# A change to a kernel

A Trainium2 kernel in Tile for eight cores. Each change is traced through the code before it is run; then its result is given, and at the end why.

## The inputs

From the reference program:

~~~python
D_MODEL = 1024
BATCH = 1
SEQ = 512
DEPTH = 2
CHUNK = 64
N_MIXERS = 2
N_SB_LAYERS = (DEPTH + 1) // 2
N_RG_LAYERS = DEPTH // 2
SB_HEADS = 16
SB_HEAD_DIM = D_MODEL // SB_HEADS
Q_BLOCK = 128
RG_WIDTH = D_MODEL
RG_BLOCKS = 16
RG_BLOCK_DIM = RG_WIDTH // RG_BLOCKS
RG_CONV = 4
RG_C = 8.0
D_FF = 4 * D_MODEL
EPS = 1e-6
kernel_name = 'hybrid_stickbreak_rglru_encoder'
_drawn_inputs = setup_float32
def setup_float32(seed: int = 0) -> dict:
    key = jax.random.key(0)
    ks = jax.random.split(key, 20)
    f32 = jnp.float32
    res_scale = (2.0 * DEPTH) ** -0.5
    x = jax.random.normal(ks[0], (BATCH, SEQ, D_MODEL), f32)
    norm_mix = 1.0 + 0.02 * jax.random.normal(ks[1], (DEPTH, D_MODEL), f32)
    norm_mlp = 1.0 + 0.02 * jax.random.normal(ks[2], (DEPTH, D_MODEL), f32)
    mlp_w1 = jax.random.normal(ks[3], (DEPTH, D_MODEL, D_FF), f32) * D_MODEL ** -0.5
    mlp_w2 = jax.random.normal(ks[4], (DEPTH, D_FF, D_MODEL), f32) * (D_FF ** -0.5 * res_scale)
    sb_w_qkv = jax.random.normal(ks[5], (N_SB_LAYERS, D_MODEL, 3 * D_MODEL), f32) * D_MODEL ** -0.5
    sb_w_o = jax.random.normal(ks[6], (N_SB_LAYERS, D_MODEL, D_MODEL), f32) * (D_MODEL ** -0.5 * res_scale)
    rg_w_in = jax.random.normal(ks[7], (N_RG_LAYERS, D_MODEL, 2 * RG_WIDTH), f32) * D_MODEL ** -0.5
    rg_conv_w = jax.random.normal(ks[8], (N_RG_LAYERS, RG_CONV, RG_WIDTH), f32) * RG_CONV ** -0.5
    rg_conv_b = 0.01 * jax.random.normal(ks[9], (N_RG_LAYERS, RG_WIDTH), f32)
    rg_w_a = jax.random.normal(ks[10], (N_RG_LAYERS, RG_BLOCKS, RG_BLOCK_DIM, RG_BLOCK_DIM), f32) * RG_BLOCK_DIM ** -0.5
    rg_b_a = 0.01 * jax.random.normal(ks[11], (N_RG_LAYERS, RG_WIDTH), f32)
    rg_w_x = jax.random.normal(ks[12], (N_RG_LAYERS, RG_BLOCKS, RG_BLOCK_DIM, RG_BLOCK_DIM), f32) * RG_BLOCK_DIM ** -0.5
    rg_b_x = 0.01 * jax.random.normal(ks[13], (N_RG_LAYERS, RG_WIDTH), f32)
    u = jax.random.uniform(ks[14], (N_RG_LAYERS, RG_WIDTH), f32, 0.9, 0.999)
    s = u ** (1.0 / RG_C)
    rg_lambda = jnp.log(s) - jnp.log1p(-s)
    rg_w_o = jax.random.normal(ks[15], (N_RG_LAYERS, RG_WIDTH, D_MODEL), f32) * (RG_WIDTH ** -0.5 * res_scale)
    norm_final = 1.0 + 0.02 * jax.random.normal(ks[16], (D_MODEL,), f32)
    return {'x': x, 'norm_mix': norm_mix, 'norm_mlp': norm_mlp, 'mlp_w1': mlp_w1, 'mlp_w2': mlp_w2,
            'sb_w_qkv': sb_w_qkv, 'sb_w_o': sb_w_o, 'rg_w_in': rg_w_in, 'rg_conv_w': rg_conv_w,
            'rg_conv_b': rg_conv_b, 'rg_w_a': rg_w_a, 'rg_b_a': rg_b_a, 'rg_w_x': rg_w_x,
            'rg_b_x': rg_b_x, 'rg_lambda': rg_lambda, 'rg_w_o': rg_w_o, 'norm_final': norm_final}
def setup_float32(seed=0):
    import zlib
    import numpy as np
    out = dict(_drawn_inputs(seed))
    spreads = {}
    factors = {'norm_mix': 4.687,
     'norm_mlp': 3.514,
     'rg_conv_b': 13.136,
     'rg_b_a': 64.0,
     'rg_b_x': 51.19,
     'norm_final': 8.1}
    for name, (base, spread) in spreads.items():
        noise = np.random.default_rng([zlib.crc32(name.encode()), seed]).standard_normal(out[name].shape)
        drawn = base * np.exp(spread * noise) if base else spread * noise
        out[name] = __import__('jax').numpy.asarray(drawn.astype(out[name].dtype))
    for name, factor in factors.items():
        out[name] = (out[name] * factor).astype(out[name].dtype)
    return out
def setup_inputs():
    return {k: jnp.asarray(v).astype(jnp.bfloat16) for k, v in setup_float32(0).items()}
~~~

## The kernel

This version passes the check below. Parts that the changes do not touch are left out, as marked.

~~~python
# ... lines 1 to 5 stand in the diff
AF = mybir.ActivationFunctionType
OP = mybir.AluOpType
EIGHT = ("core_a", "core_b", "hbm")
D = 1024
C = 128
NCH = 4
# ... lines 12 to 18 stand in the diff
        "norm_mlp": (None, EIGHT),
        "mlp_w1": (None, None, EIGHT),
        "mlp_w2": (None, EIGHT, None),
        "sb_w_o": (None, None, EIGHT),
        "rg_conv_w": (None, None, EIGHT),
        "rg_conv_b": (None, EIGHT),
        "rg_w_a": (None, EIGHT, None, None),
        "rg_b_a": (None, EIGHT),
        "rg_w_x": (None, EIGHT, None, None),
        "rg_b_x": (None, EIGHT),
        "rg_lambda": (None, EIGHT),
        "rg_w_o": (None, None, EIGHT),
    }
class Slot:
    def __init__(self, kind):
        self.kind, self.idx, self.users, self.left, self.end = kind, None, [], 0, 0.0
class Op:
    def __init__(self, eng, dur, fn, deps, use, chunk, lat, tail):
        self.eng, self.dur, self.fn, self.deps, self.use = eng, dur, fn, deps, use
# ... lines 38 to 44 stand in the diff
    def __call__(self, eng, dur, fn, deps=(), use=(), lat=0.0, tail=0.0):
        o = Op(eng, dur, fn, [d for d in deps if d is not None], list(use), self.chunk, lat, tail)
        for s in o.use:
            s.users.append(o)
        self.ops.append(o)
        return o
    def at(self, t):
        o = Op(None, 0.0, None, [], [], 0, 0.0, 0.0)
        o.finish = t
        return o
    def plan(self):
        for o in self.ops:
            live = [d for d in o.deps if d.finish is None]
            o.wait = len(live)
            for d in live:
                d.succ.append(o)
            o.ready = max([d.finish for d in o.deps if d.finish is not None], default=0.0)
# ... lines 62 to 68 stand in the diff
        pipe = 0.0
        order = []
        while len(order) < len(self.ops):
            best = None
            for e in engines:
# ... lines 74 to 79 stand in the diff
                            need[s.kind] = need.get(s.kind, 0) + 1
                    ok = True
                    for kind, n in need.items():
                        if len(self.slots[kind]) < n:
                            ok = False
                            break
                        t = max(t, sorted(self.slots[kind])[n - 1][0])
                    if not ok:
                        continue
                    key = (t, -(o.level - self.bias * o.chunk))
                    if cand is None or key < cand[0]:
                        cand = (key, o, t)
                if cand is not None and (best is None or cand[2] < best[2]):
                    best = cand
            _, o, t = best
            e = o.eng
            for s in o.use:
                if s.idx is None:
                    have = sorted(self.slots[s.kind])
                    s.idx = have[0][1]
# ... lines 100 to 106 stand in the diff
                o.finish = t + o.dur + o.tail
            pool[e].remove(o)
            order.append(o)
            for s in o.use:
                s.left -= 1
                s.end = max(s.end, o.finish)
                if s.left == 0:
                    self.slots[s.kind].append((s.end + self.HOP, s.idx))
            for n in o.succ:
                n.wait -= 1
                n.ready = max(n.ready, o.finish + (0.0 if n.eng == e else self.HOP))
                if n.wait == 0:
                    pool[n.eng].append(n)
        self.span = max(o.finish for o in order)
        return sorted(order, key=lambda o: o.start)
def kernel(tc, ins, outs):
    nc = tc.nc
    V, S, P, T = nc.vector, nc.scalar, nc.gpsimd, nc.tensor
    S.preload_act_table_set("natural_log_exp_and_others")
    out = outs[0][0]
    x_in = ins["x"][0]
    pid = nc.sync.partition_id()
    own = bass.ds(pid * C, C)
    with (
        tc.sbuf_pool(name="w", bufs=1) as wp,
# ... lines 132 to 134 left out
    ):
        warm = wp.tile([128, 512], BF, name="warm")
        P.memset(warm[:], 0.0)
        ident = wp.tile([128, 128], BF, name="ident")
        negtri = wp.tile([128, 128], BF, name="negtri")
        maskT = wp.tile([128, 128], BF, name="maskT")
        negone = wp.tile([128, 128], BF, name="negone")
        onesb = wp.tile([128, 128], BF, name="onesb")
        onesd = wp.tile([128, 128], BF, name="onesd")
        blk = wp.tile([128, 128], F32, name="blk")
        epst = wp.tile([128, 1], F32, name="epst")
        V.memset(onesb[:], 1.0)
        V.memset(negone[:], -1.0)
        V.memset(onesd[:], 1.0 / (16 * D))
        V.memset(epst[:], EPS)
        P.affine_select(ident[:], onesb[:], pattern=[[1, 128]], compare_op=OP.is_equal,
                        fill=0.0, base=0, channel_multiplier=-1)
        P.affine_select(negtri[:], negone[:], pattern=[[-1, 128]], compare_op=OP.is_gt,
                        fill=0.0, base=0, channel_multiplier=1)
# ... lines 154 to 207 stand in the diff
        g0f = wp.tile([128, 8], F32, name="g0f")
# ... lines 209 to 215 stand in the diff
            return [ap.tile(shape, dt, name=f"{name}{c}") for c in range(n)]
        qp = per_chunk("qp", [128, 2, 128], BF)
        kT = per_chunk("kT", [128, 128], BF)
        vv = per_chunk("vv", [128, 128], BF)
        osd = per_chunk("osd", [128, 128], BF)
        og = per_chunk("og", [128, 8, 128], BF)
        x1 = per_chunk("x1", [128, 128], F32)
        x2 = x1
        x3 = per_chunk("x3", [128, 128], F32)
        pay = [per_chunk(f"pay{i}", [128, 128], BF) for i in range(3)]
# ... lines 226 to 232 left out
        xcb = ap.tile([128, 3 + NCH * C], F32, name="xcb")
        V.memset(xcb[:, 0:3], 0.0)
# ... lines 235 to 239 left out
        fsd = per_chunk("fsd", [128, 128], BF)
        fg = per_chunk("fg", [128, 8, 128], BF)
        for c in range(NCH):
            P.memset(qp[c][:], 0.0)
        N_ATT, N_HT, N_U, N_YB, N_RG, N_SQ, N_SUM = 2, 2, 3, 2, 2, 2, 2
# ... lines 245 to 248 left out
        hTs = ring("hT", N_HT, [128, 8, 128], BF)
# ... lines 250 to 252 left out
        g_xc = ring("g_xc", N_RG, [128, 128], F32)
        g_xb = ring("g_xb", N_RG, [128, 128], BF)
        g_arg = ring("g_arg", N_RG, [128, 3, 128], F32)
        g_s = ring("g_s", N_RG, [128, 128], F32)
        g_a = g_xc
        g_m = ring("g_m", N_RG, [128, 128], F32)
        g_i = g_s
        sqs = ring("sq", N_SQ, [128, 128], BF)
        s_4 = ring("s_4", N_SUM, [128, 4, 128], BF)
        s_2 = ring("s_2", N_SUM, [128, 2, 128], F32)
        s_y = ring("s_y", N_SUM, [128, 128], F32)
        s_s = ring("s_s", N_SUM, [128, 2], F32)
        sqd = ap.tile([128, D], BF, name="sqd")
# ... lines 266 to 275 stand in the diff
            return 75.0 + rate * n
        def pe_ns(n):
            return 0.53 * n
        with tc.collective(replica_groups=[list(range(8))], shared_outs=shared, sems=n_sems) as cc:
            used = [0]
            def exchange(dst, src, deps, use=(), big=True, **kw):
                def go():
                    sem = cc.sems[used[0]]
                    used[0] += 1
                    inc = cc.remote_dma_broadcast_einops(dst, src(), remote_sem=sem, **kw)
                    cc.wait_inc(sem, inc, acquire=[dst])
                return op("G", 350.0, go, deps, use, lat=750.0 if big else 100.0)
# ... lines 288 to 294 stand in the diff
                m = op("T", pe_ns(128), lambda: T.matmul(banks[b.idx][:, 0:128], lhsT=onesb[:], rhs=sqs[sq.idx][:], start=True, stop=True), [q], [sq, b])
                k = op("V", v_ns(128), lambda: V.tensor_copy(sss[i][c][:], banks[b.idx][0:16, 0:128]), [m], [b])
                gs = exchange(ssg[i][c][:], lambda: sss[i][c][:], [k], big=False, repeat="R p f -> S (R p) f")
                return gx, gs
            qd, kd, vd = {}, {}, {}
            def s0(c):
                o1 = op("A", a_ns(1024), lambda: S.activation(sqd[:], xt[c][:], AF.Square, accum_out=rs0[c][:, 0:1]), [load_x[c]])
                o2 = op("A", a_ns(1), lambda: S.activation(rs0[c][:, 1:2], rs0[c][:, 0:1], AF.Ln, scale=1.0 / D, bias=epst[:]), [o1])
                o3 = op("A", a_ns(1), lambda: S.activation(rs0[c][:, 1:2], rs0[c][:, 1:2], AF.Exp, scale=-0.5), [o2])
                rb = Slot("bank")
                o4 = op("T", pe_ns(512), lambda: T.matmul(banks[rb.idx][:, 0:128], lhsT=rs0[c][:, 1:2].to_broadcast([128, 128]), rhs=identf[:], start=True, stop=True), [o3], [rb])
                o5 = op("A", a_ns(128), lambda: S.copy(rsB[2][c][:], banks[rb.idx][:, 0:128]), [o4], [rb])
                hT, b0, b1 = Slot("hT"), Slot("bank"), Slot("bank")
                ht = []
                for half, b in enumerate((b0, b1)):
                    def tr(half=half, b=b):
# ... lines 311 to 317 stand in the diff
                        for k in range(4):
                            ht.append(op("A", a_ns(128), lambda k=k, b=b: S.activation(hTs[hT.idx][:, 4 + k], banks[b.idx][:, k * 128:(k + 1) * 128], AF.Copy, scale=g0f[:, 4 + k:5 + k]), [t], [b, hT]))
                bq, bk, bv = Slot("bank"), Slot("bank"), Slot("bank")
                def proj(b, t):
                    for k in range(8):
                        T.matmul(banks[b.idx][:, 0:128], lhsT=wqkv[:, t, k], rhs=hTs[hT.idx][:, k], start=(k == 0), stop=(k == 7))
                def projv():
                    for k in range(8):
                        T.matmul(banks[bv.idx][:, 0:128], lhsT=hTs[hT.idx][:, k], rhs=wqkv[:, 2, k], start=(k == 0), stop=(k == 7))
                pq = op("T", pe_ns(1024), lambda: proj(bq, 0), ht + [load_qkv[0]], [hT, bq])
                pk = op("T", pe_ns(1024), lambda: proj(bk, 1), ht + [load_qkv[1]], [hT, bk])
                pv = op("T", pe_ns(1024), projv, ht + [load_qkv[2]], [hT, bv])
                qd[c] = []
                for h_ in range(2):
                    r = slice(h_ * 64, h_ * 64 + 64)
                    qd[c].append(op("V", v_ns(128), lambda r=r, h_=h_: V.scalar_tensor_tensor(qp[c][r, h_], banks[bq.idx][r, 0:128], 0.125, rsB[2][c][r], OP.mult, OP.mult), [pq, o5], [bq]))
                kd[c] = op("V", v_ns(128), lambda: V.tensor_tensor(kT[c][:], banks[bk.idx][:, 0:128], rsB[2][c][:], OP.mult), [pk, o5], [bk])
                vd[c] = op("A", a_ns(128), lambda: S.activation(vv[c][:], banks[bv.idx][:, 0:128], AF.Copy, scale=rs0[c][:, 1:2]), [pv, o3], [bv])
            def s1(c):
                zb = [Slot("bank") for _ in range(c // 2 + 1)]
                at = Slot("att")
                def z(kb, lo=0, hi=256):
                    return banks[zb[kb // 2].idx][:, (kb % 2) * 256 + lo:(kb % 2) * 256 + hi]
                def scores(g):
                    for kb in range(2 * g, min(2 * g + 2, c + 1)):
                        T.matmul(z(kb), lhsT=kT[kb][:], rhs=qp[c][:].rearrange("p h q -> p (h q)"), start=(kb % 2 == 0), stop=(kb < c), skip_group_check=True)
                        if kb == c:
                            for h_ in range(2):
                                T.matmul(z(c, h_ * 128, h_ * 128 + 128), lhsT=ident[:], rhs=maskT[:], start=False, stop=True, skip_group_check=True)
                zs, Ls, dep = [], [], None
                for g in range(len(zb)):
# ... lines 349 to 351 left out
                    zs.append(op("T", pe_ns(n + (256 if e == c + 1 else 0)), lambda g=g: scores(g), qd[c] + [kd[kb] for kb in range(2 * g, e)], [*zb, at] if g == 0 else [zb[g]]))
                    zall = lambda g=g, n=n: banks[zb[g].idx][:, 0:n].rearrange("p (b q) -> p b q", q=256)
                    m = op("V", v_ns(n), lambda s_=s_, zall=zall: V.tensor_scalar(a_z[at.idx][:, s_], zall(), 40.0, None, OP.min), [zs[g]], [zb[g], at])
                    e1 = op("A", a_ns(n), lambda s_=s_: S.activation(a_z[at.idx][:, s_], a_z[at.idx][:, s_], AF.Exp), [m], [at])
                    e2 = op("A", a_ns(n), lambda s_=s_: S.activation(a_z[at.idx][:, s_], a_z[at.idx][:, s_], AF.Ln, bias=1.0), [e1], [at])
                    lf = op("V", v_ns(n), lambda s_=s_, zall=zall: V.tensor_tensor(a_L[at.idx][:, s_], zall(), a_z[at.idx][:, s_], OP.max), [e2], [zb[g], at])
                    lb = op("G", 80.0 + 1.1 * n, lambda s_=s_: P.tensor_copy(a_b[at.idx][:, s_], a_L[at.idx][:, s_]), [lf], [at])
                    Ls.append((lf, lb))
                def tri(kb):
                    for k2 in range(kb, c + 1):
                        T.matmul(z(kb), lhsT=(negtri if k2 == kb else negone)[:], rhs=a_b[at.idx][:, k2], start=False, stop=(k2 == c), skip_group_check=True)
                po = Slot("bank")
                wd = []
                for g in reversed(range(len(zb))):
# ... lines 366 to 369 left out
                    tr = [op("T", pe_ns(256 * (c + 1 - kb)), lambda kb=kb: tri(kb), lbs + [Ls[g][0]], [zb[g], at]) for kb in range(2 * g, e)]
                    zall = lambda g=g, n=n: banks[zb[g].idx][:, 0:n].rearrange("p (b q) -> p b q", q=256)
                    t = op("V", v_ns(n), lambda s_=s_, zall=zall: V.tensor_tensor(a_z[at.idx][:, s_], zall(), a_L[at.idx][:, s_], OP.subtract), tr, [zb[g], at])
                    wd.append((g, op("A", a_ns(n), lambda s_=s_: S.activation(a_w[at.idx][:, s_], a_z[at.idx][:, s_], AF.Exp), [t], [at])))
                first = True
                pd = None
                for g, w in wd:
                    e = min(2 * g + 2, c + 1)
                    def pv(g=g, e=e, first=first):
                        for kb in range(2 * g, e):
                            T.matmul(banks[po.idx][:, 0:256], lhsT=vv[kb][:], rhs=a_w[at.idx][:, kb], start=(first and kb == 2 * g), stop=(g == 0 and kb == e - 1))
                    pd = op("T", pe_ns((e - 2 * g) * 256), pv, [w, pd] + [vd[kb] for kb in range(2 * g, e)], [at, po])
                    first = False
                d0 = op("A", a_ns(128), lambda: S.copy(osd[c][0:64, :], banks[po.idx][0:64, 0:128]), [pd], [po])
                d1 = op("V", v_ns(128), lambda: V.tensor_copy(osd[c][64:128, :], banks[po.idx][64:128, 128:256]), [pd], [po])
                return allgather(og[c][:], osd[c][:], [d0, d1])
            def s2(c, gd):
                b = Slot("bank")
                def mm():
# ... lines 389 to 395 stand in the diff
            def hidden(l, i, c, gx):
                b, u = Slot("bank"), Slot("u")
                ud = []
                for hf in range(2):
                    def mm(hf=hf):
                        for m in (2 * hf, 2 * hf + 1):
# ... lines 402 to 408 stand in the diff
                    ud.append(op("V", v_ns(256, 0.52), lambda rt=rt, ut=ut: V.tensor_tensor(ut(), rt(), rt(), OP.mult), [r], [u]))
                return u, ud
            def s3(c, gx):
                u, ud = hidden(0, 0, c, gx)
                yb = Slot("yb")
                ev = []
                for hf in range(2):
                    b = Slot("bank")
                    def mm(hf=hf, b=b):
                        for m in range(4):
# ... lines 419 to 425 stand in the diff
                    else:
                        ev.append(op("A", a_ns(256), lambda src=src: S.copy(ybs[yb.idx][:, 4:6], src()[:, 0:2]), [d], [b, yb]))
                        ev.append(op("V", v_ns(256), lambda src=src: V.tensor_copy(ybs[yb.idx][:, 6:8], src()[:, 2:4]), [d], [b, yb]))
                return exchange(yg[0][c][:], lambda: ybs[yb.idx][:], ev, [yb], rearrange="R p S f -> S p R f")
            def row_norm(i, c, power, gs):
                b = Slot("bank")
                m = op("T", pe_ns(128), lambda: T.matmul(banks[b.idx][:, 0:128], lhsT=onesd[:], rhs=ssg[i][c][:], start=True, stop=True), [gs], [b])
                l = op("A", a_ns(128), lambda: S.activation(rsB[i][c][:], banks[b.idx][:, 0:128], AF.Ln, bias=epst[:]), [m], [b])
                return op("A", a_ns(128), lambda: S.activation(rsB[i][c][:], rsB[i][c][:], AF.Exp, scale=power), [l])
            def sum8(src, s, deps):
                o1 = op("V", v_ns(512, 0.52), lambda: V.tensor_tensor(s_4[s.idx][:], src[:, 0:4], src[:, 4:8], OP.add), deps, [s])
                o2 = op("V", v_ns(256), lambda: V.tensor_tensor(s_2[s.idx][:], s_4[s.idx][:, 0:2], s_4[s.idx][:, 2:4], OP.add), [o1], [s])
                return op("V", v_ns(128), lambda: V.tensor_tensor(s_y[s.idx][:], s_2[s.idx][:, 0], s_2[s.idx][:, 1], OP.add), [o2], [s])
            def s4(c, gy, gs, xd):
                r = row_norm(0, c, -1.0, gs)
                s = Slot("sum")
                y = sum8(yg[0][c], s, [gy])
                y = op("V", v_ns(128), lambda: V.tensor_tensor(s_y[s.idx][:], s_y[s.idx][:], rsB[0][c][:], OP.mult), [y, r], [s])
                y = op("V", v_ns(128), lambda: V.tensor_tensor(x2[c][:], x1[c][:], s_y[s.idx][:], OP.add), [y, xd], [s])
                gx, gs = publish(1, c, lambda: x2[c][:], 2, [y])
                return gx, gs, y
            conv_d, scan_d = {}, {}
            def s5(c, gx, gs):
                g, bx, bg = Slot("rg"), Slot("bank"), Slot("bank")
# ... lines 450 to 463 stand in the diff
                gn = op("V", v_ns(128), lambda: V.tensor_tensor(g_n[g.idx][:], banks[bg.idx][:, 0:128], rb[:], OP.mult), [m0, rd], [bg, g])
                bp = Slot("bank")
# ... lines 466 to 472 stand in the diff
                p3 = op("G", 260.0, lambda: P.tensor_scalar(g_arg[g.idx][:, 0], g_s[g.idx][:], -40.0, None, OP.max), [p2], [g])
                ar = [op("V", v_ns(128), lambda i=i: V.tensor_scalar(g_arg[g.idx][:, 1 + i], banks[bp.idx][:, i * 128:(i + 1) * 128], smf[:, 8 + i:9 + i], -40.0, OP.add, OP.max), [gm], [bp, g]) for i in range(2)]
                def sigm(part, dep):
                    n = 128 * (part.stop - part.start)
                    v = lambda: g_arg[g.idx][:, part]
                    o = op("A", a_ns(n), lambda: S.activation(v(), v(), AF.Exp, scale=-1.0), dep, [g])
                    o = op("A", a_ns(n), lambda: S.activation(v(), v(), AF.Ln, bias=1.0), [o], [g])
                    return op("A", a_ns(n), lambda: S.activation(v(), v(), AF.Exp, scale=-1.0), [o], [g])
                sri = sigm(slice(1, 3), ar)
                sgl = sigm(slice(0, 1), [p3])
                m = op("A", a_ns(128), lambda: S.activation(g_m[g.idx][:], g_arg[g.idx][:, 1], AF.Exp, scale=cst[:, 2:3]), [sri], [g])
                a = op("A", a_ns(128), lambda: S.activation(g_a[g.idx][:], g_arg[g.idx][:, 1], AF.Exp, scale=cst[:, 1:2]), [sri], [g])
                m = op("V", 120.0, lambda: V.tensor_scalar(g_m[g.idx][:], g_m[g.idx][:], 1.0, -1.0e-18, OP.subtract, OP.min), [m], [g])
                m = op("A", a_ns(128), lambda: S.activation(g_m[g.idx][:], g_m[g.idx][:], AF.Ln, scale=-1.0), [m], [g])
                m = op("A", a_ns(128), lambda: S.activation(g_m[g.idx][:], g_m[g.idx][:], AF.Exp, scale=0.5), [m], [g])
                ix = op("V", v_ns(128), lambda: V.tensor_tensor(g_i[g.idx][:], g_arg[g.idx][:, 2], g_xb[g.idx][:], OP.mult), [sri, p3], [g])
                gg = op("G", 400.0, lambda: P.tensor_tensor(g_n[g.idx][:], g_n[g.idx][:], g_arg[g.idx][:, 0], OP.mult), [sgl], [g])
                m = op("V", v_ns(128), lambda: V.tensor_tensor(g_m[g.idx][:], g_m[g.idx][:], g_i[g.idx][:], OP.mult), [m, ix], [g])
                sc = op("V", 320.0, lambda: V.tensor_tensor_scan(hs[c][:], g_a[g.idx][:], g_m[g.idx][:], 0.0 if c == 0 else hs[c - 1][:, C - 1:C], OP.mult, OP.add), [m, a, scan_d.get(c - 1)], [g])
                scan_d[c] = sc
                y = op("V", v_ns(128), lambda: V.tensor_tensor(rsd[c][:], hs[c][:], g_n[g.idx][:], OP.mult), [sc, gg], [g])
                return allgather(rg[c][:], rsd[c][:], [y])
            def s6(c, gr, xd):
                b = Slot("bank")
# ... lines 497 to 503 stand in the diff
                t = op("T", pe_ns(512), lambda: T.matmul(banks[bt.idx][:, 0:128], lhsT=x3[c][:], rhs=identf[:], start=True, stop=True), [x], [bt])
                t = op("A", a_ns(128), lambda: S.copy(tsd[c][:], banks[bt.idx][:, 0:128]), [t], [bt])
                gt = exchange(tg[c][:], lambda: tsd[c][:], [t], rearrange="R (S t) c -> S (t R) c", sizes=dict(t=16))
                return gx, gs, gt
            def s7(c, gx, gs):
                u, ud = hidden(1, 2, c, gx)
                bc = Slot("bank")
                r = op("T", 60.0, lambda: T.matmul(banks[bc.idx][:, 0:1], lhsT=ssg[2][c][:], rhs=onesd[:, 0:1], start=True, stop=True), [gs], [bc])
                r = op("A", a_ns(1), lambda: S.activation(rsc[c][:], banks[bc.idx][:, 0:1], AF.Ln, bias=epst[:]), [r], [bc])
                r = op("A", a_ns(1), lambda: S.activation(rsc[c][:], rsc[c][:], AF.Exp, scale=-1.0), [r])
                yb = Slot("yb")
                ev = []
                for n in range(2):
                    b = Slot("bank")
# ... lines 518 to 524 stand in the diff
                    else:
                        ev.append(op("A", a_ns(256), lambda b=b, yf=yf: S.activation(yf()[:, 512:768], banks[b.idx][:, 0:256], AF.Copy, scale=rsc[c][:]), [d, r], [b, yb]))
                        ev.append(op("V", v_ns(256), lambda b=b, yf=yf: V.tensor_scalar(yf()[:, 768:1024], banks[b.idx][:, 256:512], rsc[c][:], None, OP.mult), [d, r], [b, yb]))
                return exchange(yg[1][c][:], lambda: ybs[yb.idx][:].rearrange("p s f -> p (s f)"), ev, [yb], rearrange="R (S t) (g c) -> S (t g) R c", sizes=dict(t=16, g=8))
            def s8(c, gy, gt):
                s, b = Slot("sum"), Slot("bank")
                y = sum8(yg[1][c], s, [gy])
                y = op("V", v_ns(128), lambda: V.tensor_tensor(s_y[s.idx][:], s_y[s.idx][:], tg[c][:], OP.add), [y, gt], [s])
                q = op("A", a_ns(128), lambda: S.activation(s_2[s.idx][:, 0], s_y[s.idx][:], AF.Square, accum_out=s_s[s.idx][:, 0:1]), [y], [s])
# ... lines 534 to 557 stand in the diff
                go = s1(c)
                gx, gs, xd = s2(c, go)
                gy = s3(c, gx)
                gx, gs, xd = s4(c, gy, gs, xd)
                gr = s5(c, gx, gs)
                gx, gs, gt = s6(c, gr, xd)
                gy = s7(c, gx, gs)
                s8(c, gy, gt)
            order = op.plan()
# ... lines 567 to 572 stand in the diff
~~~

## The check

Each version is built for the chip and then run in the instruction-level simulator with its race detector on. The run must end, and the outputs must be finite and agree with the reference within bounds. A version can fail by a data race, a semaphore race, a deadlock, NaN or inf, wrong values, a read of memory that it has not written, or a refusal by the build. The simulator fills memory that was never written with NaN and refuses most reads of bytes that still belong to an earlier tile. Tile gives a tile its slot at its first write; tiles of one tag take their slots in the order in which the code first writes them, while other ready work may be reordered; a deadlock over slots is found when the kernel is built.

## Change 1, to the kernel above

~~~diff
--- before.py
+++ after.py
@@ -1,5 +1,4 @@
 import concourse.bass as bass
-import concourse.tile as tile
 from concourse import mybir
 BF = mybir.dt.bfloat16
 F32 = mybir.dt.float32
@@ -12,7 +11,7 @@
 EPS = 1e-6
 GELU_C = 2.0 * 0.7978845608028654
 NEG = -1.0e30
-BIAS = 500.0
+BIAS = 3000.0
 PLAN_LOG = []
 def input_shard_spec():
     return {
@@ -38,7 +37,7 @@
         self.chunk, self.lat, self.tail = chunk, lat, tail
         self.succ, self.wait, self.ready, self.start, self.finish, self.level = [], 0, 0.0, None, None, 0.0
 class Planner:
-    HOP = 90.0
+    HOP, ISSUE, LAND = 90.0, 1350.0, 1100.0
     def __init__(self, slots, bias):
         self.ops, self.chunk, self.bias = [], 0, bias
         self.slots = {k: [(0.0, i) for i in range(n)] for k, n in slots.items()}
@@ -62,7 +61,7 @@
             for s in o.use:
                 s.left = len(s.users)
         for o in reversed(self.ops):
-            o.level = o.dur + o.lat + o.tail + max([s.level + self.HOP for s in o.succ], default=0.0)
+            o.level = o.dur + o.lat + o.tail + (2400.0 if o.eng in "SZ" else 800.0 if o.lat else 0.0) + max([s.level + self.HOP for s in o.succ], default=0.0)
         engines = sorted({o.eng for o in self.ops})
         free = {e: 0.0 for e in engines}
         pool = {e: [o for o in self.ops if o.eng == e and o.wait == 0] for e in engines}
@@ -74,6 +73,8 @@
                 cand = None
                 for o in pool[e]:
                     t = max(free[e], o.ready)
+                    if e == "S":
+                        t = max(t, pipe - self.ISSUE)
                     need = {}
                     for s in o.use:
                         if s.idx is None:
@@ -100,7 +101,10 @@
                     self.slots[s.kind] = have[1:]
             o.start = t
             free[e] = t + o.dur
-            if o.lat:
+            if e in "SZ":
+                pipe = max(pipe, t + self.ISSUE) + o.lat
+                o.finish = pipe + self.LAND
+            elif o.lat:
                 pipe = max(pipe, t + o.dur + 300.0) + o.lat
                 o.finish = pipe + 500.0
             else:
@@ -154,54 +158,33 @@
         V.memset(maskT[:], 0.0)
         P.affine_select(maskT[:], maskT[:], pattern=[[1, 128]], compare_op=OP.is_gt,
                         fill=NEG, base=0, channel_multiplier=-1)
+        blk_i = wp.tile([128, 128], F32, name="blk_i")
+        V.memset(blk_i[:], 1.0 / D)
+        P.affine_select(blk[:].rearrange("p (t g) -> p t g", g=8), blk_i[:].rearrange("p (t g) -> p t g", g=8),
+                        pattern=[[-8, 16], [0, 8]], compare_op=OP.is_ge, fill=0.0, base=0, channel_multiplier=1)
+        P.affine_select(blk[:].rearrange("p (t g) -> p t g", g=8), blk[:].rearrange("p (t g) -> p t g", g=8),
+                        pattern=[[8, 16], [0, 8]], compare_op=OP.is_ge, fill=0.0, base=7, channel_multiplier=-1)
         identf = wp.tile([128, 128], F32, name="identf")
         P.tensor_copy(identf[:], ident[:])
         xt = [ap.tile([128, D], BF, name=f"xt{c}") for c in range(NCH)]
         wqkv = wp.tile([128, 3, 8, 128], BF, name="wqkv")
+        qkv_src = ins["sb_w_qkv"][0].rearrange("(k p) (t c) -> p t k c", p=128, t=3)
         g0 = wp.tile([128, 8], BF, name="g0")
-        qkv_src = ins["sb_w_qkv"][0].rearrange("(k p) (t c) -> p t k c", p=128, t=3)
-        nc.sync.dma_start(out=xt[0][:], in_=x_in[0:C, :])
-        nc.sync.dma_start(out=wqkv[:, 0], in_=qkv_src[:, 0, :, own])
-        nc.sync.dma_start(out=wqkv[:, 1], in_=qkv_src[:, 1, :, own])
-        nc.sync.dma_start(out=g0[:], in_=ins["norm_mix"][0].rearrange("(k p) -> p k", p=128),
-                          allow_slow_non_contiguous=True)
-        nc.sync.dma_start(out=wqkv[:, 2], in_=qkv_src[:, 2, :, own])
-        for c in range(1, NCH):
-            nc.sync.dma_start(out=xt[c][:], in_=x_in[c * C:(c + 1) * C, :])
         xo = wp.tile([128, NCH, 128], BF, name="xo")
-        nc.sync.dma_start(out=xo[:], in_=x_in.rearrange("(c p) d -> p c d", p=128)[:, :, own])
         wo = wp.tile([128, 8, 128], BF, name="wo")
-        nc.sync.dma_start(out=wo[:], in_=ins["sb_w_o"][0].rearrange("(k p) n -> p k n", p=128))
         sm = wp.tile([128, 12], BF, name="sm")
-        nc.sync.dma_start(out=sm[:, 0:2], in_=ins["norm_mlp"].rearrange("l p -> p l"), allow_slow_non_contiguous=True)
         w1 = [wp.tile([128, 8, 512], BF, name=f"w1_{l}") for l in range(2)]
         w2 = [wp.tile([128, 4, D], BF, name=f"w2_{l}") for l in range(2)]
-        def load_mlp(l):
-            src = ins["mlp_w1"][l].rearrange("(k p) n -> p k n", p=128)
-            for k in (0, 4):
-                nc.sync.dma_start(out=w1[l][:, k:k + 4], in_=src[:, k:k + 4])
-            src = ins["mlp_w2"][l].rearrange("(k p) n -> p k n", p=128)
-            for k in (0, 2):
-                nc.sync.dma_start(out=w2[l][:, k:k + 2], in_=src[:, k:k + 2])
-        load_mlp(0)
         win = wp.tile([128, 2, 8, 128], BF, name="win")
-        for t in range(2):
-            nc.sync.dma_start(out=win[:, t], in_=ins["rg_w_in"][0].rearrange("(k p) (t c) -> p t k c", p=128, t=2)[:, t, :, own])
-        nc.sync.dma_start(out=sm[:, 2:3], in_=ins["norm_mix"][1, own].unsqueeze(1), allow_slow_non_contiguous=True)
-        nc.sync.dma_start(out=sm[:, 3:7], in_=ins["rg_conv_w"][0].rearrange("t p -> p t"), allow_slow_non_contiguous=True)
-        for i, n in enumerate(("rg_conv_b", "rg_b_a", "rg_b_x", "rg_lambda")):
-            nc.sync.dma_start(out=sm[:, 7 + i:8 + i], in_=ins[n][0].unsqueeze(1), allow_slow_non_contiguous=True)
         wax = wp.tile([128, 2, 128], BF, name="wax")
+        wo2 = wp.tile([128, 8, 128], BF, name="wo2")
+        gf = wp.tile([128, 128], BF, name="gf")
         P.memset(wax[:], 0.0)
-        for i, n in enumerate(("rg_w_a", "rg_w_x")):
-            for b in range(2):
-                nc.sync.dma_start(out=wax[b * 64:(b + 1) * 64, i, b * 64:(b + 1) * 64], in_=ins[n][0, b])
-        wo2 = wp.tile([128, 8, 128], BF, name="wo2")
-        nc.sync.dma_start(out=wo2[:], in_=ins["rg_w_o"][0].rearrange("(k p) n -> p k n", p=128))
-        load_mlp(1)
-        gf = wp.tile([128, 128], BF, name="gf")
-        for t in range(16):
-            nc.sync.dma_start(out=gf[t * 8:(t + 1) * 8, :], in_=ins["norm_final"].rearrange("(g c) -> g c", g=8))
+        S.dma_start(out=xt[0][:], in_=x_in[0:C, :])
+        S.dma_start(out=g0[:], in_=ins["norm_mix"][0].rearrange("(k p) -> p k", p=128), allow_slow_non_contiguous=True)
+        S.dma_start(out=xt[1][:], in_=x_in[C:2 * C, :])
+        for t in range(3):
+            nc.sync.dma_start(out=wqkv[:, t], in_=qkv_src[:, t, :, own])
         banks = [pp.tile([128, 512], F32, name=f"bank{i}") for i in range(8)]
         for i in range(9):
             T.matmul(banks[7][:], lhsT=warm[:, 0:128], rhs=warm[:], start=True, stop=True)
@@ -209,7 +192,6 @@
         V.tensor_copy(g0f[:], g0[:])
         smf = wp.tile([128, 12], F32, name="smf")
         cst = wp.tile([128, 4], F32, name="cst")
-        blk_i = wp.tile([128, 128], F32, name="blk_i")
         def per_chunk(name, shape, dt):
             return [ap.tile(shape, dt, name=f"{name}{c}") for c in range(NCH)]
         def ring(name, n, shape, dt):
@@ -266,10 +248,34 @@
         shared = [t[:] for g in (og, *xg, *ssg, *yg, rg, tg, fg) for t in g]
         n_sems = len(shared)
         op = Planner(dict(bank=8, att=N_ATT, hT=N_HT, u=N_U, yb=N_YB, rg=N_RG, sq=N_SQ, sum=N_SUM), BIAS)
-        load_x = [op.at(t) for t in (2500.0, 8500.0, 9500.0, 10500.0)]
-        load_qkv = [op.at(t) for t in (4500.0, 6000.0, 7500.0)]
-        load_wo, load_w1, load_w2 = op.at(13000.0), (op.at(16500.0), op.at(33000.0)), (op.at(20000.0), op.at(37000.0))
-        load_win, load_wo2, load_sm = op.at(23500.0), op.at(30000.0), op.at(13000.0)
+        def load(ns, dst, src, **kw):
+            return op("S", 400.0, lambda: nc.sync.dma_start(out=dst, in_=src, **kw), lat=ns)
+        load_x = [op.at(3400.0), op.at(4400.0)]
+        load_qkv = [op.at(t) for t in (5900.0, 7300.0, 8800.0)]
+        for c in range(2, NCH):
+            load_x.append(load(794.0, xt[c][:], x_in[c * C:(c + 1) * C, :]))
+        slow = dict(allow_slow_non_contiguous=True)
+        load_xo = load(728.0, xo[:], x_in.rearrange("(c p) d -> p c d", p=128)[:, :, own])
+        src = ins["sb_w_o"][0].rearrange("(k p) n -> p k n", p=128)
+        load_wo = [load(728.0, wo[:, k:k + 4], src[:, k:k + 4]) for k in (0, 4)]
+        load_sm = [load(112.0, sm[:, 0:2], ins["norm_mlp"].rearrange("l p -> p l"), **slow),
+                   load(56.0, sm[:, 2:3], ins["norm_mix"][1, own].unsqueeze(1), **slow)]
+        load_cw = [load(224.0, sm[:, 3:7], ins["rg_conv_w"][0].rearrange("t p -> p t"), **slow)]
+        for i, n in enumerate(("rg_conv_b", "rg_b_a", "rg_b_x", "rg_lambda")):
+            load_cw.append(load(56.0, sm[:, 7 + i:8 + i], ins[n][0].unsqueeze(1), **slow))
+        load_w1, load_w2 = [], []
+        for l in range(2):
+            src = ins["mlp_w1"][l].rearrange("(k p) n -> p k n", p=128)
+            load_w1.append([load(780.0, w1[l][:, k:k + 2], src[:, k:k + 2]) for k in (0, 2, 4, 6)])
+            src = ins["mlp_w2"][l].rearrange("(k p) n -> p k n", p=128)
+            load_w2.append([load(780.0, w2[l][:, k:k + 1], src[:, k:k + 1]) for k in range(4)])
+        src = ins["rg_w_in"][0].rearrange("(k p) (t c) -> p t k c", p=128, t=2)
+        load_win = [[load(728.0, win[:, t, k:k + 4], src[:, t, k:k + 4, own]) for k in (0, 4)] for t in range(2)]
+        load_wax = [load(30.0, wax[b * 64:(b + 1) * 64, i, b * 64:(b + 1) * 64], ins[n][0, b])
+                    for i, n in enumerate(("rg_w_a", "rg_w_x")) for b in range(2)]
+        src = ins["rg_w_o"][0].rearrange("(k p) n -> p k n", p=128)
+        load_wo2 = [load(728.0, wo2[:, k:k + 4], src[:, k:k + 4]) for k in (0, 4)]
+        load_gf = [load(12.0, gf[t * 8:(t + 1) * 8, :], ins["norm_final"].rearrange("(g c) -> g c", g=8)) for t in range(16)]
         def a_ns(n):
             return 100.0 + 0.74 * n
         def v_ns(n, rate=1.03):
@@ -288,7 +294,7 @@
             def allgather(dst, src, deps):
                 return exchange(dst, lambda: src, deps, repeat="R p f -> S p R f")
             def publish(i, c, xsrc, g_col, deps, use=()):
-                p = op("A", a_ns(128), lambda: S.activation(pay[i][c][:], xsrc(), AF.Copy, scale=smf[:, g_col:g_col + 1]), deps, use)
+                p = op("A", a_ns(128), lambda: S.activation(pay[i][c][:], xsrc(), AF.Copy, scale=smf[:, g_col:g_col + 1]), [*deps, gains], use)
                 gx = allgather(xg[i][c][:], pay[i][c][:], [p])
                 sq, b = Slot("sq"), Slot("bank")
                 q = op("A", a_ns(128), lambda: S.activation(sqs[sq.idx][:], xsrc(), AF.Square), deps, [*use, sq])
@@ -311,7 +317,7 @@
                         for k in range(4):
                             kk = half * 4 + k
                             T.matmul(banks[b.idx][:, k * 128:(k + 1) * 128], lhsT=xt[c][:, kk * 128:(kk + 1) * 128], rhs=ident[:], start=True, stop=True)
-                    t = op("T", pe_ns(512), tr, [load_x[c]], [b])
+                    t = op("T", pe_ns(512), tr, [load_x[c]], [b, hT])
                     if half == 0:
                         ht.append(op("V", v_ns(512), lambda b=b: V.tensor_tensor(hTs[hT.idx][:, 0:4], banks[b.idx][:].rearrange("p (k t) -> p k t", k=4), g0f[:, 0:4].unsqueeze(2).to_broadcast([128, 4, 128]), OP.mult), [t], [b, hT]))
                     else:
@@ -389,7 +395,7 @@
                     for k in range(8):
                         T.matmul(banks[b.idx][:, 0:128], lhsT=wo[:, k], rhs=og[c][:, k], start=(k == 0), stop=False)
                     T.matmul(banks[b.idx][:, 0:128], lhsT=xo[:, c], rhs=ident[:], start=False, stop=True)
-                m = op("T", pe_ns(1152), mm, [gd, load_wo, load_sm], [b])
+                m = op("T", pe_ns(1152), mm, [gd, load_xo, *load_wo], [b])
                 gx, gs = publish(0, c, lambda: banks[b.idx][:, 0:128], 0, [m], [b])
                 x = op("V", v_ns(128), lambda: V.tensor_copy(x1[c][:], banks[b.idx][:, 0:128]), [m], [b])
                 return gx, gs, x
@@ -402,7 +408,7 @@
                             for k in range(8):
                                 T.matmul(banks[b.idx][:, m * 128:(m + 1) * 128], lhsT=w1[l][:, k, m * 128:(m + 1) * 128], rhs=xg[i][c][:, k],
                                          start=(k == 0), stop=(k == 7))
-                    h = op("T", pe_ns(2048), mm, [gx, load_w1[l]], [b])
+                    h = op("T", pe_ns(2048), mm, [gx, *load_w1[l]], [b, u])
                     rt = lambda hf=hf: us[u.idx][:, 2 * hf:2 * hf + 2].rearrange("p m t -> p (m t)")
                     ut = lambda hf=hf: us[u.idx][:, 2 * hf:2 * hf + 2].rearrange("p m t -> p (m t)")
                     r = op("A", a_ns(256), lambda hf=hf, rt=rt: S.activation(rt(), banks[b.idx][:, hf * 256:(hf + 1) * 256], AF.Relu), [h], [b, u])
@@ -419,7 +425,7 @@
                             mc = hf * 4 + m
                             for k in range(4):
                                 T.matmul(banks[b.idx][:, m * 128:(m + 1) * 128], lhsT=w2[0][:, k, mc * 128:(mc + 1) * 128], rhs=us[u.idx][:, k], start=(k == 0), stop=(k == 3))
-                    d = op("T", pe_ns(2048), mm, ud + [load_w2[0]], [u, b])
+                    d = op("T", pe_ns(2048), mm, ud + load_w2[0], [u, b])
                     src = lambda b=b: banks[b.idx][:].rearrange("p (m t) -> p m t", m=4)
                     if hf == 0:
                         ev.append(op("A", a_ns(512), lambda src=src: S.copy(ybs[yb.idx][:, 0:4], src()), [d], [b, yb]))
@@ -450,14 +456,14 @@
                 def mm(b, t):
                     for k in range(8):
                         T.matmul(banks[b.idx][:, 0:128], lhsT=win[:, t, k], rhs=xg[1][c][:, k], start=(k == 0), stop=(k == 7))
-                m1 = op("T", pe_ns(1024), lambda: mm(bx, 1), [gx, load_win], [bx, g])
-                m0 = op("T", pe_ns(1024), lambda: mm(bg, 0), [gx, load_win], [bg, g])
+                m1 = op("T", pe_ns(1024), lambda: mm(bx, 1), [gx, *load_win[1]], [bx, g])
+                m0 = op("T", pe_ns(1024), lambda: mm(bg, 0), [gx, *load_win[0]], [bg, g])
                 rd = row_norm(1, c, -0.5, gs)
                 rb = rsB[1][c]
                 lo = c * C
                 x0 = op("V", v_ns(128), lambda: V.tensor_tensor(xcb[:, lo + 3:lo + 3 + C], banks[bx.idx][:, 0:128], rb[:], OP.mult), [m1, rd], [bx])
                 conv_d[c] = x0
-                o = op("V", 120.0, lambda: V.tensor_scalar(g_xc[g.idx][:], xcb[:, lo:lo + C], smf[:, 3:4], smf[:, 7:8], OP.mult, OP.add), [x0], [g])
+                o = op("V", 120.0, lambda: V.tensor_scalar(g_xc[g.idx][:], xcb[:, lo:lo + C], smf[:, 3:4], smf[:, 7:8], OP.mult, OP.add), [x0, consts], [g])
                 for tap in range(1, 3):
                     o = op("V", v_ns(128), lambda tap=tap: V.scalar_tensor_tensor(g_xc[g.idx][:], xcb[:, lo + tap:lo + tap + C], smf[:, 3 + tap:4 + tap], g_xc[g.idx][:], OP.mult, OP.add), [o], [g])
                 xb = op("V", v_ns(128), lambda: V.scalar_tensor_tensor(g_xb[g.idx][:], xcb[:, lo + 3:lo + 3 + C], smf[:, 6:7], g_xc[g.idx][:], OP.mult, OP.add), [o], [g])
@@ -466,7 +472,7 @@
                 def gates():
                     for i in range(2):
                         T.matmul(banks[bp.idx][:, i * 128:(i + 1) * 128], lhsT=wax[:, i], rhs=g_xb[g.idx][:], start=True, stop=True)
-                gm = op("T", pe_ns(256), gates, [xb], [bp, g])
+                gm = op("T", pe_ns(256), gates, [xb, *load_wax], [bp, g])
                 sg = op("A", a_ns(128), lambda: S.activation(g_s[g.idx][:], g_n[g.idx][:], AF.Square), [gn], [g])
                 p1 = op("G", 260.0, lambda: P.tensor_scalar(g_s[g.idx][:], g_s[g.idx][:], 0.044715 * GELU_C, GELU_C, OP.mult, OP.add), [sg], [g])
                 p2 = op("G", 400.0, lambda: P.tensor_tensor(g_s[g.idx][:], g_s[g.idx][:], g_n[g.idx][:], OP.mult), [p1], [g])
@@ -497,7 +503,7 @@
                 def mm():
                     for k in range(8):
                         T.matmul(banks[b.idx][:, 0:128], lhsT=wo2[:, k], rhs=rg[c][:, k], start=(k == 0), stop=(k == 7))
-                m = op("T", pe_ns(1024), mm, [gr, load_wo2], [b])
+                m = op("T", pe_ns(1024), mm, [gr, *load_wo2], [b])
                 x = op("V", v_ns(128), lambda: V.tensor_tensor(x3[c][:], x2[c][:], banks[b.idx][:, 0:128], OP.add), [m, xd], [b])
                 gx, gs = publish(2, c, lambda: x3[c][:], 1, [x])
                 bt = Slot("bank")
@@ -518,7 +524,7 @@
                     def mm(n=n, b=b):
                         for k in range(4):
                             T.matmul(banks[b.idx][:], lhsT=us[u.idx][:, k], rhs=w2[1][:, k, n * 512:(n + 1) * 512], start=(k == 0), stop=(k == 3))
-                    d = op("T", pe_ns(2048), mm, ud + [load_w2[1]], [u, b])
+                    d = op("T", pe_ns(2048), mm, ud + load_w2[1], [u, b])
                     yf = lambda: ybs[yb.idx][:].rearrange("p s f -> p (s f)")
                     if n == 0:
                         ev.append(op("A", a_ns(512), lambda b=b, yf=yf: S.activation(yf()[:, 0:512], banks[b.idx][:], AF.Copy, scale=rsc[c][:]), [d, r], [b, yb]))
@@ -534,24 +540,19 @@
                 m = op("T", 60.0, lambda: T.matmul(banks[b.idx][:, 0:1], lhsT=blk[:], rhs=s_s[s.idx][:, 0:1], start=True, stop=True), [q], [b, s])
                 l = op("A", a_ns(1), lambda: S.activation(s_s[s.idx][:, 1:2], banks[b.idx][:, 0:1], AF.Ln, bias=epst[:]), [m], [b, s])
                 l = op("A", a_ns(1), lambda: S.activation(s_s[s.idx][:, 1:2], s_s[s.idx][:, 1:2], AF.Exp, scale=-0.5), [l], [s])
-                f = op("V", v_ns(128), lambda: V.scalar_tensor_tensor(fsd[c][:], s_y[s.idx][:], s_s[s.idx][:, 1:2], gf[:], OP.mult, OP.mult), [l], [s])
+                f = op("V", v_ns(128), lambda: V.scalar_tensor_tensor(fsd[c][:], s_y[s.idx][:], s_s[s.idx][:, 1:2], gf[:], OP.mult, OP.mult), [l, *load_gf], [s])
                 fd = allgather(fg[c][:], fsd[c][:], [f])
                 dst = out[c * C:(c + 1) * C, :].rearrange("(R t) (g c) -> (t g) R c", t=16, g=8)
-                op("Z", 600.0, lambda: nc.sync.dma_start(out=dst, in_=fg[c][:]), [fd], tail=2000.0)
-            def late_consts():
-                V.tensor_copy(smf[:, 0:11], sm[:, 0:11])
-                V.tensor_scalar(cst[:, 3:4], smf[:, 10:11], -1.0, 40.0, OP.mult, OP.min)
-                S.activation(cst[:, 0:1], cst[:, 3:4], AF.Exp)
-                S.activation(cst[:, 0:1], cst[:, 0:1], AF.Ln, bias=1.0)
-                V.scalar_tensor_tensor(cst[:, 0:1], smf[:, 10:11], -1.0, cst[:, 0:1], OP.mult, OP.max)
-                V.tensor_scalar(cst[:, 1:2], cst[:, 0:1], -8.0, None, OP.mult)
-                V.tensor_scalar(cst[:, 2:3], cst[:, 0:1], -16.0, None, OP.mult)
-                V.memset(blk_i[:], 1.0 / D)
-                P.affine_select(blk[:].rearrange("p (t g) -> p t g", g=8), blk_i[:].rearrange("p (t g) -> p t g", g=8),
-                                pattern=[[-8, 16], [0, 8]], compare_op=OP.is_ge, fill=0.0, base=0, channel_multiplier=1)
-                P.affine_select(blk[:].rearrange("p (t g) -> p t g", g=8), blk[:].rearrange("p (t g) -> p t g", g=8),
-                                pattern=[[8, 16], [0, 8]], compare_op=OP.is_ge, fill=0.0, base=7, channel_multiplier=-1)
-            load_sm = op("V", 1500.0, late_consts, [load_sm])
+                op("Z", 600.0, lambda: nc.sync.dma_start(out=dst, in_=fg[c][:]), [fd], lat=1456.0)
+            cop = lambda eng, fn, deps: op(eng, 150.0, fn, deps)
+            gains = cop("V", lambda: V.tensor_copy(smf[:, 0:3], sm[:, 0:3]), load_sm)
+            k1 = cop("V", lambda: V.tensor_copy(smf[:, 3:11], sm[:, 3:11]), load_cw)
+            k1 = cop("V", lambda: V.tensor_scalar(cst[:, 3:4], smf[:, 10:11], -1.0, 40.0, OP.mult, OP.min), [k1])
+            k1 = cop("A", lambda: S.activation(cst[:, 0:1], cst[:, 3:4], AF.Exp), [k1])
+            k1 = cop("A", lambda: S.activation(cst[:, 0:1], cst[:, 0:1], AF.Ln, bias=1.0), [k1])
+            k1 = cop("V", lambda: V.scalar_tensor_tensor(cst[:, 0:1], smf[:, 10:11], -1.0, cst[:, 0:1], OP.mult, OP.max), [k1])
+            k1 = cop("V", lambda: V.tensor_scalar(cst[:, 1:2], cst[:, 0:1], -8.0, None, OP.mult), [k1])
+            consts = cop("V", lambda: V.tensor_scalar(cst[:, 2:3], cst[:, 0:1], -16.0, None, OP.mult), [k1])
             for c in range(NCH):
                 op.chunk = c
                 s0(c)
@@ -567,6 +568,15 @@
             if PLAN_LOG:
                 PLAN_LOG.append(op)
             E = mybir.EngineType
-            with tc.manual_schedule(engines={E.PE, E.Activation, E.DVE, E.Pool}):
+            with tc.manual_schedule(engines={E.PE, E.Activation, E.DVE, E.Pool, E.SP}):
+                placed = []
                 for o in order:
                     o.fn()
+                    last = nc.cur_bb.bb.instructions[-1]
+                    if o.eng == "S":
+                        gate = [(f, i) for f, i in placed[-60:] if f <= o.start]
+                        if gate:
+                            tc.add_manual_dep(last, max(gate, key=lambda g: g[0])[1].name, mybir.DependencyInfo(
+                                mybir.DependencyClass.Sync, mybir.DependencyReason.DATA))
+                    elif o.eng in "TAV":
+                        placed.append((o.finish, last))
~~~

### Trace

1. The diff in order, no judgement yet.
- The `tile` import goes, and `BIAS` becomes 3000.
- `Planner` gains `ISSUE` and `LAND`, new level weights and a finish model for engines "S" and "Z".
- `blk_i` and `blk` are built in the preamble.
- `xt[0]`, `g0` and `xt[1]` load from the Activation queue, and the three `wqkv` parts from SP. All other loads leave the preamble.
- `load` makes planner ops for `xt[2]`, `xt[3]`, `xo`, `wo`, `sm`, `w1`, `w2`, `win`, `wax`, `wo2` and `gf`.
- `publish`, `s2`, `hidden`, `s3`, `s5`, `s6`, `s7` and `s8` take new deps. `tr` also uses `hT`, and the hidden matmul also uses `u`.
- `late_consts` is split into `gains` and the `k1` chain ending in `consts`.
- `manual_schedule` also takes `E.SP`, and loads get manual dependencies.

2. `import concourse.tile as tile` is removed. No printed line uses the name `tile` bare; pools are called as `wp.tile` and `ap.tile`. Some setup lines are left out, so their use of it cannot be checked.

3. Preamble constants. `V.memset(blk_i[:], 1.0 / D)` writes the whole tile before the two `P.affine_select` calls, and `blk` was already allocated. The second select reads the result of the first on Pool, and Tile records that RAW. The only other reader of `blk` is the `s8` matmul, emitted much later. Both tiles are in SBUF, so Pool may touch them.

4. Early loads. `S.dma_start` is a plain copy from ACT, which the Trainium skill's DMA page lists as a hardware-generated path. None of its three copies uses `own`, which was made with `nc.sync.partition_id()`; every copy that does use `own` stays on `nc.sync`. `V.tensor_copy(g0f[:], g0[:])` follows the `g0` load in the text, so Tile makes it wait. `op.at` merely estimates the arrival of `xt[0]`, `xt[1]` and `wqkv`; their DMAs precede all planner functions, so a wrong estimate only delays a reader.

5. The central question: the other loads are now emitted when the planner places them. Can a reader be emitted before its load, so that no RAW edge exists and it reads memory that has not been written? `plan` puts an op in the pool only once `wait` is 0, and `n.ready` is at least the producer's finish. A load's finish is `pipe + self.LAND`, later than its start, so sorting by start puts every named dependency first. Each reader therefore needs its edge:
- `xt[2]`, `xt[3]`: `load_x` has two `at` entries and two appended loads, so indices 2 and 3 match. The Square op and both `tr` ops name `load_x[c]`.
- `xo`, `wo`: `[gd, load_xo, *load_wo]`; the halves k=0 and k=4 cover 0 to 7.
- `w1[l]`: `*load_w1[l]`, four pieces of two k. `w2[l]`: `ud + load_w2[0]` and `ud + load_w2[1]`, four pieces of one k.
- `win`: m1 reads t=1 and names `load_win[1]`; m0 reads t=0 and names `load_win[0]`.
- `wax`: `[xb, *load_wax]`, four blocks. The zero blocks come from the earlier Pool memset, ordered before the DMAs by Tile.
- `wo2`: `*load_wo2`. `gf`: `*load_gf`, 16 slices of 8 partitions, 128 in all.

Every moved load has its edge.

6. Small constants. `gains` copies `sm[:, 0:3]` after `load_sm`, which writes columns 0:2 and 2:3. The other copy takes 3:11 after `load_cw`, which writes 3:7 and then 7, 8, 9, 10. `publish` reads `smf` columns 0, 2 and 1, and its payload op names `gains`; its Square op reads no gain. In `s5` the first conv op names `consts`; taps and `xb` chain on it. `ar` reads `smf[:, 8 + i]` through `gm`, which depends on `xb`. The exponentials read `cst[:, 2:3]` and `cst[:, 1:2]` through `sri`, which depends on `ar`. `cst[:, 1:2]` is written by the `k1` just before `consts`. The chain closes for every column.

7. Does the closure over `gains` and `consts` resolve? Both are assigned before the chunk loop calls `s0` or `s2`. `load` receives `dst` and `src` as arguments, so reassigning the outer `src` changes no earlier load. `s3` binds its own local `src`. Names resolve.

8. Shapes: `wo[:, k:k + 4]` and its source are [128,4,128]; `w1` pieces are [128,2,512]; `w2` pieces [128,1,1024]; `win[:, t, k:k + 4]` [128,4,128]. These match.

9. Can the new slot use starve the planner, leaving `best` as None? `tr` now takes a bank and `hT` together, and a hidden matmul takes `b` and `u` together. Earlier, chunk 2 could hold b0 while waiting for one of two `hT` slots; now neither is taken without the other. `s.left` counts users from the same list, so the extra users are counted off. Loads use no slot, so waits on `gains`, `consts` or weights end without any bank. The full search over banks cannot be run by hand, but the new edges add no hold-and-wait cycle.

10. Conv history. The first conv op of chunk 1 reads `xcb[:, 128:256]`, whose columns 128 to 130 come from chunk 0's x0, and its deps `[x0, consts]` do not name that. Could chunk 1 come first? With m1(0) and m1(1) both held for `load_win[1]`, the key at equal t is `-(level - 3000*chunk)`, so chunk 0 wins by more than with 500. Its norm inputs come from a shorter attention chain. A reversal would need chunk 0's x0 to fall behind chunk 1's whole chain, which no printed line produces. It is only a residual risk.

11. SP and manual dependencies. The loop takes `last` after `o.fn()`; for a load this should be the DMA. `placed` holds only earlier T, A and V instructions, with finish at most `o.start`, so the gate is already emitted. Data waits, queue order and gates all point backward in emission order, so no wait cycle forms. Output copies share SP: the chunk 0 output needs `gf`, `wo2` and the second MLP's weights, so those loads come first. Were the edge to run the other way, a gate would wait for a load that itself waits on little. The call omits `reason`; whether it is optional cannot be read here.

12. PSUM and exchanges. Bank contents and start flags are unchanged. Semaphores are still taken in emission order from `used[0]`, the same on every core, and each exchange has its own destination. New order alone makes no shared wait.

13. Weighing. The riskiest new accesses are the weight and constant reads moved behind planner loads; the explicit deps such as `*load_w1[l]`, `[x0, consts]` and `[*deps, gains]` close them. What remains is the planner's order for `xcb` and the builder's acceptance of the manual edge, neither shown to fail. The forecast is that the version passes.

Verdict before the run: it passes the check (chance of passing: 77 in 100).

### Result

The version passed the check.

## Why change 1 passed

A near version read memory that it had not written, or went out of bounds:

~~~text
concourse.bass_interp.WorkerFailure: Worker process crashed during simulation: 1 (exit code 1), 7 (exit code 1), 8 (exit code 1)
Worker 1 raised ValueError: gf_151: access pattern [[1024, 16], [1, 1024]] at element offset 0, with 2-byte elements, spans bytes [0, 2048) of each partition, counted from the tensor's first byte there, but the tensor's bytes there are [0, 256). On trn2 a run past the end does not wrap into the next partition: it lands on whatever is allocated after the tensor in the same one. Keep the access inside the tensor, or allocate one tensor that covers the whole range
(The other workers' errors are in this exception's `raised`, and on stderr.)
~~~

From that version to this one:

~~~diff
--- before.py
+++ after.py
@@ -12,5 +12,5 @@
 GELU_C = 2.0 * 0.7978845608028654
 NEG = -1.0e30
-BIAS = 500.0
+BIAS = 3000.0
 PLAN_LOG = []
 def input_shard_spec():
@@ -276,5 +276,5 @@
         src = ins["rg_w_o"][0].rearrange("(k p) n -> p k n", p=128)
         load_wo2 = [load(728.0, wo2[:, k:k + 4], src[:, k:k + 4]) for k in (0, 4)]
-        load_gf = [load(60.0, gf[:].rearrange("(t g) c -> t g c", g=8), ins["norm_final"].rearrange("(g c) -> g c", g=8).unsqueeze(0).to_broadcast([16, 8, 128]))]
+        load_gf = [load(12.0, gf[t * 8:(t + 1) * 8, :], ins["norm_final"].rearrange("(g c) -> g c", g=8)) for t in range(16)]
         def a_ns(n):
             return 100.0 + 0.74 * n
~~~

The place where the near version broke is the load of `gf`, a `[128, 128]` bf16 tile with 128 × 2 = 256 bytes per partition. It needs `norm_final` repeated over 16 groups of 8 partitions.

The near version did this in one DMA through `gf[:].rearrange("(t g) c -> t g c", g=8)`. Its message gives `[[1024, 16], [1, 1024]]`: dim 0 steps 1024 elements, which is 8 rows of 128, and the remaining 8 × 128 elements form one run of 1024, or 2048 bytes. That run stays in one partition, so it passes the tile's 256 bytes.

The message says that a run past the end does not wrap into the next partition. The Trainium skill's DMA page agrees, and adds that the partition comes from dim 0 only.

This version writes `gf[t * 8:(t + 1) * 8, :]` for `t in range(16)`. Each piece has 8 partitions in dim 0, one row apart, and 128 elements along the row; the source view is 8 × 128 as well. The 16 pieces cover 128 partitions, and `[l, *load_gf]` puts all of them before the read in `s8`.

The near version also had `BIAS = 500.0`. The printed message, worker 1's, names only `gf`, and an address pattern does not depend on planner order; the errors of workers 7 and 8 are not printed. BIAS 500.0 with the sliced load placed by this version's planner is not run.

On a chip. No chip run of this version is shown, and a pass in the simulator leaves that open.

The trace in hindsight. The forecast was right. For the near version's fault the deciding step was 5, with "16 slices of 8 partitions, 128 in all", though it counted coverage and never tested which dim carries the partitions; step 8's shape list leaves `gf` out. No step's conclusion is false, though step 11 is loose in one place: the test on finish selects `gate`, while `placed` holds the last instruction of every earlier T, A and V op, whatever its finish.

The pass settles for this schedule the `xcb` order left open in step 10 and, in step 11, that the builder accepts a manual dependency without `reason`. It also shows that the planner found a full order, where step 9 stopped short of the search. Step 2 rested partly on left-out setup lines.

To carry over. When loads of one SBUF tile are merged or split, write out the access pattern on the SBUF side: partitions must come from dim 0, and the later dims must stay within the tile's bytes in one partition.
